# A change to a kernel

A Trainium2 kernel in raw Bass. Each change is traced through the code before it is run; then its result is given, and at the end why.

## The inputs

From the reference program:

~~~python
D_MODEL = 1024
BATCH = 1
SEQ = 256
DEPTH = 2
CHUNK = 64
HEAD_DIM = 64
SWA_HEADS = 8
SWA_KV_HEADS = 2
SWA_WINDOW = 128
WINDOW_CHUNKS = SWA_WINDOW // CHUNK
NUM_BUCKETS = 32
MAX_DISTANCE = 128
GLA_HEADS = 4
GLA_DK = 64
GLA_DV = 128
GLA_GATE_RANK = 16
GLA_GATE_TAU = 16.0
CONV_CH = 512
CONV_K = 3
BRANCH_WIDTH = 512
N_BRANCH = 3
MEM_LEN = 256
X_HEADS = 4
X_HEAD_DIM = D_MODEL // X_HEADS
DENSE_FF = 2816
N_EXPERTS = 8
TOP_K = 2
EXPERT_FF = 3584
MOE_BLOCK = 128
N_DENSE = (DEPTH + 1) // 2
N_MOE = DEPTH // 2
LN_EPS = 1e-5
DEEPNORM_ALPHA = (2 * DEPTH) ** 0.25
DEEPNORM_BETA = (8 * DEPTH) ** -0.25
IN_SPLITS = [SWA_HEADS * HEAD_DIM, SWA_KV_HEADS * HEAD_DIM, SWA_KV_HEADS * HEAD_DIM,
             GLA_HEADS * GLA_DK, GLA_HEADS * GLA_DK, GLA_HEADS * GLA_DV, GLA_HEADS * GLA_DV, GLA_GATE_RANK,
             CONV_CH, CONV_CH, CONV_CH,
             N_BRANCH * D_MODEL]
D_IN = sum(IN_SPLITS)
kernel_name = 'hybrid_gated_swa_gla_conv_moe_deepnorm'
~~~

The reference program's inputs, by name, type and shape:

~~~text
x: float32 [1, 256, 1024]
mem: float32 [1, 256, 1024]
w_in: float32 [2, 1024, 6928]
b_merge: float32 [2, 3, 1024]
attn_sink: float32 [2, 8]
rel_bias: float32 [32, 8]
w_alpha2: float32 [2, 16, 256]
b_alpha2: float32 [2, 256]
gla_gain: float32 [2, 512]
conv_w: float32 [2, 3, 512]
w_branch: float32 [2, 3, 512, 1024]
w_out: float32 [2, 1024, 1024]
ln1_g: float32 [2, 1024]
ln1_b: float32 [2, 1024]
w_xq: float32 [2, 1024, 1024]
w_xkv: float32 [2, 1024, 2048]
w_xo: float32 [2, 1024, 1024]
ln2_g: float32 [2, 1024]
ln2_b: float32 [2, 1024]
w_ff_gu: float32 [1, 1024, 5632]
w_ff_d: float32 [1, 2816, 1024]
w_router: float32 [1, 1024, 8]
b_router: float32 [1, 8]
w_e_gu: float32 [1, 8, 1024, 7168]
w_e_d: float32 [1, 8, 3584, 1024]
ln3_g: float32 [2, 1024]
ln3_b: float32 [2, 1024]
~~~

## The kernel

This version passes the check below. Parts that the changes do not touch are left out, as marked.

~~~python
from contextlib import ExitStack
import concourse.bass as bass
from concourse import mybir
F32 = mybir.dt.float32
F32R = mybir.dt.float32r
I32 = mybir.dt.int32
U32 = mybir.dt.uint32
ALU = mybir.AluOpType
ACT = mybir.ActivationFunctionType
AX = mybir.AxisListType
P = 128
DEPTH = 2
T = 256
TT = T // P
D = 1024
KD = D // P
CHUNK = 64
NC = T // CHUNK
BUCKETS = 32
SWA_HEADS = 8
PAIRS = 4
RANK = 16
BRANCH = 512
KB = BRANCH // P
FF = 2816
EXPERTS = 8
# ... lines 27 to 30 left out
REL = 192
UNIT = 2048
RAW = 6
SPLIT = 3
C_Q, C_K, C_V, C_BQ, C_BK, C_BV, C_BR, C_LR, C_CB, C_CC, C_CH, C_G = (
# ... lines 36 to 42 left out
class Plan:
    def __init__(self):
# ... lines 45 to 47 left out
        self.bank = {}
        self.before = {}
# ... lines 50 to 55 stand in the diff
            if banks is None:
# ... lines 57 to 62 left out
        self.bank[key] = got
    def unit(self, key, floats=UNIT, n=1, ring=0, banks=None):
        self.unit_no[key] = len(self.units)
        self.units.append((key, floats))
# ... lines 67 to 73 stand in the diff
        self.take(key, n, ring, banks)
# ... lines 75 to 83 stand in the diff
        p.unit((l, "bk"))
# ... lines 85 to 111 left out
        for half in range(2):
            for b in range(3):
                p.unit((l, "gate", half, b, 0))
# ... lines 115 to 128 stand in the diff
        p.unit((l, "xq", 2))
# ... lines 130 to 140 left out
        p.step((l, "xo", 3))
# ... lines 142 to 148 stand in the diff
                p.unit((l, "fu", n))
            for n in range(FF // 256):
                last = n == FF // 256 - 1
                p.unit((l, "fd", n), n=0)
                if n == 0:
                    p.take((l, "ffn"), 4, 4)
# ... lines 155 to 161 stand in the diff
    if not first:
# ... lines 163 to 187 left out
def hybrid_layers(nc, t, scratch, out):
    dense = plan_dense()
# ... lines 190 to 195 left out
    U0 = len(dense.units)
    S0 = route.steps
    ctx = ExitStack()
    with ctx:
        KIB = 1024
        base = (nc.sbuf_base + 63) // 64 * 64
        def at(name, shape, dt, off):
            return nc.alloc_sbuf_tensor_at(name, shape, dt, offset=base + int(off))
        def sem(name):
            return ctx.enter_context(nc.semaphore(name))
# ... lines 206 to 209 left out
        xT_hi = at("xT_hi", [P, KD, T], F32R, 104 * KIB)
        xT_lo = at("xT_lo", [P, KD, T], F32R, 112 * KIB)
# ... lines 212 to 217 stand in the diff
        cu = at("cu", [P, KB, T + 8], F32, A0 + 28 * KIB)
        cy = at("cy", [P, KB, T], F32, A0 + 33 * KIB)
        merged_hi = at("merged_hi", [P, KD, T], F32R, A0 + 24 * KIB)
        merged_lo = at("merged_lo", [P, KD, T], F32R, A0 + 32 * KIB)
# ... lines 222 to 224 left out
        gates = at("gates", [P, 2, 4, T], F32, A0 + 40 * KIB)
# ... lines 226 to 233 left out
        gla = at("gla", [P, TT, BRANCH], F32, A0 + 52.5 * KIB)
# ... lines 235 to 241 stand in the diff
        xprob = at("xprob", [P, 4, TT, T], F32, A0 + 48 * KIB)
# ... lines 243 to 248 stand in the diff
        hT_lo = at("hT_lo", [P, NF, T], F32R, A0 + 22 * KIB)
# ... lines 250 to 260 left out
        acc = at("acc", [P, TT, D], F32, 104 * KIB)
# ... lines 262 to 265 left out
        def small(name, shape, dt=F32):
            n = 1
            for s in shape[1:]:
                n *= s
            o = off[0]
            off[0] += (4 * n + 31) // 32 * 32
            return at(name, shape, dt, o)
        mats = small("mats", [P, 3, P])
        ident, later, earlier = (mats[:, i, :] for i in range(3))
        ones = small("ones", [P, P])
        ind = small("ind", [P, 4])
        bias = small("bias", [P, PAIRS, P])
# ... lines 278 to 284 stand in the diff
        w_rt_lo = small("w_rt_lo", [P, KD, EXPERTS], F32R)
# ... lines 286 to 290 left out
# ... lines 291 to 297 stand in the diff
# ... lines 298 to 319 left out
        onehot = at("onehot", [BUCKETS, REL], F32, A0)
        table = at("table", [BUCKETS, SWA_HEADS], F32, A0 + 1 * KIB)
        diag = at("diag", [SWA_HEADS, REL], F32, A0 + 2 * KIB)
        iota = at("iota", [P, P], F32, 118 * KIB)
        iota8 = at("iota8", [P, EXPERTS], F32, 118.5 * KIB)
        bank = [ctx.enter_context(nc.psum_tensor(f"bank{i}", [P, 512], F32)) for i in range(8)]
# ... lines 326 to 328 left out
        unit_done = sem("unit_done")
        step_done = sem("step_done")
        drained = [sem(f"drained{i}") for i in range(8)]
# ... lines 332 to 338 stand in the diff
        gain_loaded = sem("gain_loaded")
        zeroed = sem("zeroed")
        ln_loaded = sem("ln_loaded")
# ... lines 342 to 345 left out
        pool_link = sem("pool_link")
# ... lines 347 to 354 left out
        yb_ready = sem("yb_ready")
        state_ready = sem("state_ready")
        y_ready = sem("y_ready")
        gate_used = sem("gate_used")
        sum_ready = sem("sum_ready")
        var_ready = sem("var_ready")
# ... lines 361 to 366 stand in the diff
# ... lines 367 to 377 left out
        router_ready = sem("router_ready")
        picked_ready = sem("picked_ready")
# ... lines 380 to 385 stand in the diff
                return unit_done, dense.unit_no[key] + 1
            return step_done, dense.step_no[key] + 1
# ... lines 388 to 432 left out
        for i, (key, _) in enumerate(dense.units):
# ... lines 434 to 437 left out
        def _(sp):
# ... lines 439 to 477 left out
            sp.wait_ge(routed, 1)
            over = sp.value_load(ovi[0:1, 0:1], min_val=0, max_val=OVER)
            with sp.If(over > 0):
                with sp.Fori(0, OVER) as m:
# ... lines 482 to 488 stand in the diff
        def _(pool):
            links = [0]
            def link(ins):
                links[0] += 1
                ins.then_inc(pool_link, 1)
# ... lines 494 to 503 stand in the diff
# ... lines 504 to 513 left out
            pool.dma_start(scratch.rearrange("(h i r) -> h i r", h=SWA_HEADS, i=CHUNK),
                           diag[:, :].unsqueeze(1).to_broadcast((SWA_HEADS, CHUNK, REL))).then_inc(bias_out, 16)
            pool.wait_ge(bias_out, 16)
            for g in range(2):
                src = bass.AP(scratch.tensor, scratch.offset + 4 * g * CHUNK * REL + CHUNK - 1,
                              [[REL - 1, CHUNK], [CHUNK * REL, PAIRS], [1, P]])
                load(bias[64 * g:64 * g + 64, :, :], src, bias_loaded)
# ... lines 521 to 560 stand in the diff
                links[0] += 1
                ins.then_inc(act_link, 1)
                act.wait_ge(act_link, links[0])
            def round_until(n):
                for u in range(split[0], min(n, U0)):
                    act.wait_ge(raw_loaded[u % RAW], raw_target[u])
                    if u >= SPLIT:
                        act.wait_ge(unit_done, u - SPLIT + 1)
                    f = dense.units[u][1]
                    act.activation(w_hi[:, u % SPLIT, 0:f], raw[:, u % RAW, 0:f], ACT.Copy).then_inc(hi_ready, 1)
                split[0] = max(split[0], n)
            def ready(key):
                round_until(dense.before[key] + SPLIT)
                act.wait_ge(*product(key))
            def done(ins, key, i=0):
# ... lines 576 to 591 stand in the diff
                    ready((l, "q", n))
                    src = pb((l, "q", n))[:, :].rearrange("p (t c i) -> p t c i", t=2, c=NC)
                    act.activation(q_bd[0:64, 2 * n:2 * n + 2, :, 0:64], src[0:64], ACT.Copy, scale=CHUNK ** -0.5)
                    done(act.activation(q_bd[64:P, 2 * n:2 * n + 2, :, 64:P], src[64:P], ACT.Copy,
                                        scale=CHUNK ** -0.5), (l, "q", n))
                ready((l, "bv", 0))
                done(act.activation(bv[:, :, 0:256], pb((l, "bv", 0))[:, :], ACT.Copy), (l, "bv", 0))
                ready((l, "z"))
                link(act.activation(kdec[:, 0, :, :], pb((l, "z"))[:, :], ACT.Abs))
                link(act.activation(kdec[:, 0, :, :], kdec[:, 0, :, :], ACT.Exp, scale=-1.0))
                act.activation(log_a[:, :, :], kdec[:, 0, :, :], ACT.Ln, bias=1.0).then_inc(log1p_ready, 1)
# ... lines 603 to 629 left out
                for half in range(2):
                    for b in range(3):
                        n = (l * 2 + half) * 3 + b
                        if n % 6 >= 2 or l:
                            act.wait_ge(gate_used, n - 1)
                        for i in range(2):
                            key = (l, "gate", half, b, i)
                            ready(key)
                            for j in range(2):
                                tile = b * KD + 4 * half + 2 * i + j
# ... lines 640 to 651 stand in the diff
# ... lines 652 to 675 left out
# ... lines 676 to 683 stand in the diff
                        if n >= 2:
# ... lines 685 to 692 stand in the diff
            def x_hi(r, use0):
                for i in range(2):
                    act.wait_ge(step_done, r)
                    act.activation(xe_hi[:, 4 * i:4 * i + 4, :], bank[i][:, :], ACT.Copy).then_inc(drained[i], 1)
# ... lines 697 to 734 left out
            for i in range(2):
                act.activation(xe_hi[:, 4 * i:4 * i + 4, :], bank[i][:, :], ACT.Copy).then_inc(drained[i], 1)
# ... lines 737 to 740 left out
# ... lines 741 to 747 stand in the diff
            links = [0]
            def link(ins):
                links[0] += 1
                ins.then_inc(dve_link, 1)
                dve.wait_ge(dve_link, links[0])
            def rest_until(n):
                for u in range(split[0], min(n, U0)):
                    dve.wait_ge(hi_ready, u + 1)
                    f = dense.units[u][1]
# ... lines 757 to 764 stand in the diff
            def pb(key, i=0):
                return bank[dense.bank[key][i][0]]
# ... lines 767 to 812 stand in the diff
# ... lines 813 to 950 left out
                done(dve.tensor_tensor(cy[:, 2:4, :], pb(key)[:, :].rearrange("p (c t) -> p c t", c=2), cy[:, 2:4, :],
                                       ALU.mult), key)
# ... lines 953 to 959 stand in the diff
                        key = (l, "branch", half, br_no)
# ... lines 961 to 965 left out
                        if br_no == 0:
# ... lines 967 to 970 left out
                            for i in range(2):
                                b, m = dense.bank[key][i]
# ... lines 973 to 1003 stand in the diff
                    dve.tensor_reduce(xmx[:, h, :], pb(key)[:, :].rearrange("p (t m) -> p t m", t=TT), AX.X, ALU.max,
                                      negate=True).then_inc(xmax_ready, 1)
                def xattn_prob(h):
                    dve.wait_ge(xexp_ready, 4 * l + h + 1)
                    link(dve.reciprocal(xrec[:, h, :], xsum[:, h, :]))
                    dve.sem_inc(drained[dense.bank[(l, "xs", h)][0][0]], 1)
# ... lines 1010 to 1024 left out
                xattn_max(3)
# ... lines 1026 to 1038 stand in the diff
                    b, m = dense.bank[(l, "fg", n)][0]
# ... lines 1040 to 1045 left out
                    src = fprod[:, n % 2, :].rearrange("p (k t) -> p k t", k=2)
# ... lines 1047 to 1062 stand in the diff
            dve.tensor_tensor(lg[:, :, :], bank[4][:, 0:TT * EXPERTS].rearrange("p (t e) -> p t e", t=TT),
                              b_rt[:, :].unsqueeze(1).to_broadcast((P, TT, EXPERTS)), ALU.add).then_inc(drained[4], 1)
# ... lines 1065 to 1175 left out
            with dve.If(over > 0):
                with dve.Fori(0, OVER) as m:
# ... lines 1178 to 1185 stand in the diff
                pe.matmul(dst, l_hi, r_hi, start=first, stop=False)
# ... lines 1187 to 1192 left out
            def begin(key):
# ... lines 1194 to 1196 left out
                hi, lo = weights(key)
# ... lines 1198 to 1219 stand in the diff
            def begin_step(key):
                await_banks(pe, dense.bank[key])
            def after(key, i=0):
                b, n = dense.bank[key][i]
                pe.wait_ge(drained[b], n + 1)
            def transposes(key, src, k0):
                begin_step(key)
                for k in range(2):
                    for i in range(TT):
# ... lines 1229 to 1249 stand in the diff
                    toks = slice(CHUNK * w, CHUNK * w + P)
                    for k in range(KD):
# ... lines 1252 to 1257 stand in the diff
                token_form((l, "bk"), xT_hi, xT_lo)
# ... lines 1259 to 1267 left out
                for c in range(NC):
# ... lines 1269 to 1273 left out
                    last.then_inc(step_done, 1)
# ... lines 1275 to 1280 stand in the diff
                    last = pe.matmul(dst, lrT[0:RANK + 1, P * i:P * i + P], alpha2[0:RANK + 1, l, :], start=True, stop=True)
                last.then_inc(step_done, 1)
# ... lines 1283 to 1345 left out
                for half in range(2):
                    for b in range(3):
# ... lines 1348 to 1351 left out
                        if half == 0 and b == 1:
# ... lines 1353 to 1374 stand in the diff
# ... lines 1375 to 1418 left out
                for h in range(4):
# ... lines 1420 to 1434 stand in the diff
                for n in range(FF // 256):
                    pe.wait_ge(h_ready, n + 1)
                    hi, lo = (w.rearrange("p (k n) -> p k n", k=2) for w in begin((l, "fd", n)))
                    for k in range(2):
                        kk = 2 * n + k
                        for i in range(TT):
                            toks = slice(P * i, P * i + P)
                            for h in range(2):
                                cols = slice(512 * h, 512 * h + 512)
# ... lines 1444 to 1452 stand in the diff
# ... lines 1453 to 1563 left out
    mats = np.stack([np.eye(P), (same & (n[:, None] > n[None, :])) / 16.0, n[:, None] < n[None, :]])
    ind = np.zeros((P, 4))
# ... lines 1566 to 1569 left out
    half, exact = BUCKETS // 2, BUCKETS // 4
# ... lines 1571 to 1573 left out
    onehot = np.zeros((BUCKETS, REL))
    onehot[bucket, np.arange(len(rel))] = 1.0
# ... lines 1576 to 1580 left out
def kernel(**inputs):
# ... lines 1582 to 1585 left out
# ... lines 1586 to 1591 stand in the diff
# ... lines 1592 to 1596 left out
~~~

## The check

Each version is built for the chip and then run in the instruction-level simulator with its race detector on. The run must end, and the outputs must be finite and agree with the reference within bounds. A version can fail by a data race, a semaphore race, a deadlock, NaN or inf, wrong values, a read of memory that it has not written, or a refusal by the build. The simulator fills memory that was never written with NaN and refuses most reads of bytes that still belong to an earlier tile. The race detector takes semaphore waits and drains, with what follows from them, as order. Queue order serves between TensorE's matmuls and transposes, except in the row-tile case below; on another engine it does not order a compute instruction's write after an earlier compute instruction's read, whatever the distance. It also counts as data races, when nothing orders them, two engines on one PSUM bank and 32-partition quadrant, reads included; two matmuls from different row tiles of one tiling mode into one bank and quadrant; and two Pool instructions in which different Q7 cores both read or both write the same 16 partitions, the cores being counted from each operand's start partition. A wait on an engine's compute instruction covers its earlier compute instructions. Most reads of SBUF or PSUM bytes last written under another tensor's name are refused, padding included.

## Change 1, to the kernel above

~~~diff
--- before.py
+++ after.py
@@ -50,6 +50,7 @@
         self.used = [0] * 8
         self.steps = 0
         self.ring = {0: 0, 4: 0}
+        self.rounded = {}
     def take(self, key, n, ring, banks=None):
         got = []
         for i in range(n):
@@ -67,7 +68,9 @@
         self.before[key] = len(self.units)
         if n:
             self.take(key, n, ring, banks)
-    def step(self, key, n=1, ring=4, banks=None):
+    def step(self, key, n=1, ring=4, banks=None, rounded=False):
+        if rounded:
+            self.rounded[key] = len(self.rounded) + 1
         self.step_no[key] = self.steps
         self.steps += 1
         self.before[key] = len(self.units)
@@ -75,9 +78,11 @@
 def plan_dense():
     p = Plan()
     for i in range(4):
-        p.step(("xT", 0, 0, i))
+        p.step(("xT", 0, 0, i), rounded=True)
     for l in range(DEPTH):
         p.unit((l, "kv"), n=2)
+        if l == 0:
+            p.step("bias")
         p.unit((l, "q", 0))
         p.unit((l, "q", 1))
         p.unit((l, "lr"), floats=KD * RANK)
@@ -115,14 +120,15 @@
                 p.unit((l, "gate", half, b, 1))
                 p.unit((l, "branch", half, b), n=2)
         for n in range(4):
+            p.step((l, "memT", n), rounded=True)
+        for n in range(4):
             p.unit((l, "out", n))
-            p.step((l, "memT", n))
         for n in range(4):
             p.unit((l, "xk", n))
+        for i in range(4):
+            p.step(("xT", l, 1, i), rounded=True)
         for n in range(4):
             p.unit((l, "xv", n))
-        for i in range(4):
-            p.step(("xT", l, 1, i))
         p.unit((l, "xq", 0))
         p.unit((l, "xq", 1))
         p.step((l, "xs", 0))
@@ -142,7 +148,7 @@
         for n in range(4):
             p.unit((l, "xw", n))
         for i in range(4):
-            p.step(("xT", l, 2, i))
+            p.step(("xT", l, 2, i), rounded=True)
         if l == 0:
             for n in range(FF // 256):
                 p.unit((l, "fg", n))
@@ -155,7 +161,7 @@
             p.unit_no[(l, "ffn")] = p.unit_no[(l, "fd", FF // 256 - 1)]
             p.before[(l, "ffn")] = len(p.units)
             for i in range(4):
-                p.step(("xT", 1, 0, i))
+                p.step(("xT", 1, 0, i), rounded=True)
     return p
 def plan_expert(first):
     p = Plan()
@@ -212,6 +218,7 @@
         A0 = 120 * KIB
         y_hi = at("y_hi", [P, 3, KB, T], F32R, A0)
         y_lo = at("y_lo", [P, 3, KB, T], F32R, A0 + 12 * KIB)
+        gain = at("gain", [P, BRANCH], F32, A0 + 20 * KIB)
         q_bd = at("q_bd", [P, PAIRS, NC, P], F32, A0 + 24 * KIB)
         prob = at("prob", [P, NC, PAIRS, P], F32, A0 + 32 * KIB)
         cc = at("cc", [P, KB, T], F32, A0 + 24 * KIB)
@@ -235,7 +242,7 @@
         msum = at("msum", [P, 4, T], F32, A0 + 64.5 * KIB)
         memT_hi = at("memT_hi", [P, KD, T], F32R, A0)
         memT_lo = at("memT_lo", [P, KD, T], F32R, A0 + 8 * KIB)
-        mem_tok = at("mem_tok", [P, TT, D], F32, A0 + 16 * KIB)
+        mem_tok = at("mem_tok", [P, TT, D], F32, A0 + 48 * KIB)
         xkT = at("xkT", [P, KD, T], F32, A0 + 24 * KIB)
         xv = at("xv", [P, TT, D], F32, A0 + 32 * KIB)
         xqT = at("xqT", [P, KD, T], F32, A0 + 40 * KIB)
@@ -243,6 +250,7 @@
         xprobT = at("xprobT", [P, 4, TT, T], F32, A0 + 64 * KIB)
         xoT_hi = at("xoT_hi", [P, KD, T], F32R, A0)
         xoT_lo = at("xoT_lo", [P, KD, T], F32R, A0 + 8 * KIB)
+        xn = at("xn", [P, 4, 2, T], F32, A0 + 48 * KIB)
         ln_gb = at("ln_gb", [P, 2, D], F32, A0 + 56 * KIB)
         NF = FF // P
         hT_hi = at("hT_hi", [P, NF, T], F32R, A0)
@@ -278,7 +286,6 @@
         sink = small("sink", [P, DEPTH, PAIRS])
         w_conv = small("w_conv", [P, DEPTH, 3, KB])
         b_gate = small("b_gate", [P, DEPTH, 3 * KD])
-        gain = small("gain", [P, BRANCH])
         alpha2 = small("alpha2", [P, DEPTH, T])
         w_rt = small("w_rt", [P, KD, EXPERTS])
         w_rt_hi = small("w_rt_hi", [P, KD, EXPERTS], F32R)
@@ -291,7 +298,8 @@
         sk = small("sk", [P, NC, PAIRS])
         dec = small("dec", [P, 2, NC])
         ms = small("ms", [P, TT, 4])
-        stats = small("stats", [P, TT, 2, 6])
+        ln_f = small("ln_f", [P, 2, 3 * DEPTH, KD])
+        stats = small("stats", [P, TT, 4, 6])
         mv = small("mv", [P, TT, 2])
         rstd = small("rstd", [P, TT])
         nmr = small("nmr", [P, TT])
@@ -332,7 +340,7 @@
         x_loaded = sem("x_loaded")
         const_loaded = sem("const_loaded")
         bias_in = sem("bias_in")
-        bias_mm = sem("bias_mm")
+        mats_loaded = sem("mats_loaded")
         bias_diag = sem("bias_diag")
         bias_out = sem("bias_out")
         bias_loaded = sem("bias_loaded")
@@ -361,6 +369,9 @@
         sqrt_ready = sem("sqrt_ready")
         scale_ready = sem("scale_ready")
         act_normed = sem("act_normed")
+        dve_normed = sem("dve_normed")
+        rounded = sem("rounded")
+        merged_ready = sem("merged_ready")
         ln_dve = sem("ln_dve")
         ln_pool = sem("ln_pool")
         xmax_ready = sem("xmax_ready")
@@ -380,6 +391,7 @@
         routed = sem("routed")
         xtok_ready = sem("xtok_ready")
         out_sent = sem("out_sent")
+        CONSTS = 16 * 12
         block = ctx.enter_context(nc.Block())
         def product(key):
             if key in dense.unit_no:
@@ -482,7 +494,7 @@
                     e = sp.value_load(ovi[0:1, bass.ds(m + 1, 1)], min_val=0, max_val=EXPERTS - 1)
                     expert(m + EXPERTS, e)
             for i in range(TT):
-                sp.wait_ge(ln_dve if i == 0 else ln_pool, 3 * DEPTH)
+                sp.wait_ge(*((ln_dve, 1) if i == 0 else (ln_pool, 3 * DEPTH)))
                 sp.dma_start(out[0, i * P:(i + 1) * P, :], x[:, i, :]).then_inc(out_sent, 16)
             sp.wait_ge(out_sent, 16 * TT)
         @block.gpsimd
@@ -494,10 +506,10 @@
                 pool.wait_ge(pool_link, links[0])
             def load(dst, src, s=const_loaded):
                 pool.dma_start(dst, src).then_inc(s, 16)
-            load(mats[:, :, :], t["c_mats"].rearrange("i p n -> p i n"))
-            load(ind[:, :], t["c_ind"])
             load(table[:, :], t["rel_bias"], bias_in)
             load(onehot[:, :], t["c_onehot"], bias_in)
+            load(ind[:, :], t["c_ind"])
+            load(ln_f[:, :, :, :].rearrange("p a n k -> p (a n k)"), t["ln_f"].rearrange("p a n k -> p (a n k)"))
             load(alpha2[0:RANK, :, :], t["w_alpha2"].rearrange("l r n -> r l n"))
             load(alpha2[RANK:RANK + 1, :, :], t["b_alpha2"].rearrange("(o l) n -> o l n", o=1))
             load(w_conv[:, :, :, :].rearrange("p l k c -> p (l k c)"),
@@ -521,40 +533,47 @@
             def zero_offdiagonal(l):
                 if l:
                     pool.wait_ge(*product(("xT", 1, 0, 0)))
-                else:
-                    pool.wait_ge(bias_mm, 1)
                 link(pool.memset(q_bd[0:64, :, :, 64:P].rearrange("p a b n -> p (a b) n"), 0.0))
                 link(pool.memset(q_bd[64:P, :, :, 0:64].rearrange("p a b n -> p (a b) n"), 0.0))
                 link(pool.memset(state[0:64, :, :, P:T].rearrange("p a b n -> p (a b) n"), 0.0))
                 pool.memset(state[64:P, :, :, 0:P].rearrange("p a b n -> p (a b) n"), 0.0).then_inc(zeroed, 1)
                 pool.wait_ge(zeroed, l + 2)
-            def layer_norm(n, g, b, l, free):
-                pool.wait_ge(*free)
-                pool.dma_start(ln_gb[:, 0, :], g[l:l + 1, :].to_broadcast((P, D))).then_inc(ln_loaded, 16)
-                pool.dma_start(ln_gb[:, 1, :], b[l:l + 1, :].to_broadcast((P, D))).then_inc(ln_loaded, 16)
+            def load_gains(n):
+                l, w = divmod(n, 3)
+                for i, v in enumerate((f"ln{w + 1}_g", f"ln{w + 1}_b")):
+                    pool.dma_start(ln_gb[:, i, :], t[v][l:l + 1, :].to_broadcast((P, D))).then_inc(ln_loaded, 16)
+            def gain_and_bias(i):
+                link(pool.tensor_tensor(x[:, i, :], x[:, i, :], ln_gb[:, 0, :], ALU.mult))
+                return pool.tensor_tensor(x[:, i, :], x[:, i, :], ln_gb[:, 1, :], ALU.add)
+            def layer_norm(n, transposed):
+                load_gains(n)
                 pool.wait_ge(ln_loaded, 32 * (n + 1))
-                pool.wait_ge(act_normed, n + 1)
-                link(pool.tensor_tensor(x[:, 1, :], x[:, 1, :], ln_gb[:, 0, :], ALU.mult))
-                pool.tensor_tensor(x[:, 1, :], x[:, 1, :], ln_gb[:, 1, :], ALU.add).then_inc(ln_pool, 1)
+                pool.wait_ge(*product(transposed + (3,)))
+                link(gain_and_bias(0))
+                gain_and_bias(1).then_inc(ln_pool, 1)
                 pool.wait_ge(ln_pool, n + 1)
             for l in range(DEPTH):
+                zero_offdiagonal(l)
+                load(gain[:, :], t["gla_gain"][l:l + 1, :].to_broadcast((P, BRANCH)), gain_loaded)
                 if l:
-                    pool.wait_ge(yb_ready, 1)
-                load(gain[:, :], t["gla_gain"][l:l + 1, :].to_broadcast((P, BRANCH)), gain_loaded)
-                zero_offdiagonal(l)
-                pool.wait_ge(*product((l, "branch", 1, 2)))
+                    layer_norm(2, ("xT", 1, 0))
+                pool.wait_ge(*product((l, "ybT", 1)))
                 pool.dma_start(mem_tok[:, :, :], t["mem"].rearrange("o (t p) d -> p (o t) d", p=P))\
                     .then_inc(mem_loaded, 16)
-                layer_norm(3 * l, t["ln1_g"], t["ln1_b"], l, product((l, "branch", 1, 2)))
-                layer_norm(3 * l + 1, t["ln2_g"], t["ln2_b"], l, (ln_dve, 3 * l + 1))
-                if l == 0:
-                    layer_norm(2, t["ln3_g"], t["ln3_b"], l, (ln_dve, 2))
+                pool.wait_ge(*product((l, "branch", 1, 2)))
+                layer_norm(3 * l, ("xT", l, 1))
+                layer_norm(3 * l + 1, ("xT", l, 2))
             pool.wait_ge(step_done, route.step_no["logits"] + 1)
             load(iota[:, :], t["c_iota"][0:1, :].to_broadcast((P, P)), late_loaded)
             load(iota8[:, :], t["c_iota"][0:1, 0:EXPERTS].to_broadcast((P, EXPERTS)), late_loaded)
-            layer_norm(5, t["ln3_g"], t["ln3_b"], 1, (ln_dve, 5))
+            load_gains(3 * DEPTH - 1)
+            pool.wait_ge(ln_loaded, 32 * 3 * DEPTH)
+            pool.wait_ge(act_normed, 6 * DEPTH)
+            gain_and_bias(1).then_inc(ln_pool, 1)
+            pool.wait_ge(ln_pool, 3 * DEPTH)
         @block.scalar
         def _(act):
+            act.dma_start(mats[:, :, :], t["c_mats"].rearrange("i p n -> p i n")).then_inc(mats_loaded, 16)
             split = [0]
             links = [0]
             def link(ins):
@@ -576,16 +595,35 @@
                 ins.then_inc(drained[dense.bank[key][i][0]], 1)
             def pb(key, i=0):
                 return bank[dense.bank[key][i][0]]
-            def normalize(n):
+            def normalize(n, src=x):
                 act.wait_ge(var_ready, n + 1)
                 act.activation(rstd[:, :], nmr[:, :], ACT.Sqrt).then_inc(sqrt_ready, 1)
                 act.wait_ge(scale_ready, n + 1)
-                act.activation(x[:, 1, :], x[:, 1, :], ACT.Identity, scale=rstd[:, 1:2], bias=nmr[:, 1:2])\
-                   .then_inc(act_normed, 1)
+                for h in range(2):
+                    cols = slice(512 * h, 512 * h + 512)
+                    act.activation(x[:, 1, cols], src[:, 1, cols], ACT.Identity, scale=rstd[:, 1:2], bias=nmr[:, 1:2])\
+                       .then_inc(act_normed, 1)
+            def round_product(key, dst, ahead=SPLIT):
+                round_until(dense.before[key] + ahead)
+                act.wait_ge(*product(key))
+                i = key[-1]
+                act.activation(dst[:, 2 * i:2 * i + 2, :], pb(key)[:, :].rearrange("p (k t) -> p k t", k=2), ACT.Copy)\
+                   .then_inc(rounded, 1)
+            def normalized_features(l, w, n, ahead=SPLIT):
+                for i in range(4):
+                    key = ("xT", l, w, i)
+                    round_until(dense.before[key] + ahead)
+                    act.wait_ge(*product(key))
+                    for k in range(2):
+                        kk = 2 * i + k
+                        ins = act.activation(xn[:, i, k, :], pb(key)[:, T * k:T * k + T], ACT.Identity,
+                                             scale=ln_f[:, 0, n, kk:kk + 1], bias=ln_f[:, 1, n, kk:kk + 1])
+                    ins.then_inc(rounded, 1)
+            for i in range(4):
+                round_product(("xT", 0, 0, i), xT_hi, ahead=2)
+            act.wait_ge(const_loaded, CONSTS)
             for l in range(DEPTH):
                 ready((l, "kv"))
-                if l == 0:
-                    act.wait_ge(bias_mm, 1)
                 done(act.activation(vwin[:, :, :], pb((l, "kv"), 1)[:, 0:3 * P], ACT.Copy), (l, "kv"), 1)
                 act.wait_ge(zeroed, l + 2)
                 for n in range(2):
@@ -640,12 +678,14 @@
                                 ins = act.activation(gates[:, n % 2, 2 * i + j, :], pb(key)[:, T * j:T * j + T],
                                                      ACT.Sigmoid, bias=b_gate[:, l, tile:tile + 1])
                             done(ins, key)
-                round_until(dense.before[(l, "memT", 3)] + SPLIT)
+                for n in range(4):
+                    round_product((l, "memT", n), memT_hi)
+                round_until(dense.before[(l, "out", 3)] + SPLIT)
+                normalize(3 * l)
                 for n in range(4):
                     ready((l, "xk", n))
                     done(act.activation(xkT[:, 2 * n:2 * n + 2, :], pb((l, "xk", n))[:, :], ACT.Copy), (l, "xk", n))
-                    if n == 1:
-                        normalize(3 * l)
+                normalized_features(l, 1, 3 * l)
                 for n in range(4):
                     ready((l, "xv", n))
                     done(act.activation(xv[:, :, 256 * n:256 * n + 256], pb((l, "xv", n))[:, :], ACT.Copy), (l, "xv", n))
@@ -676,8 +716,9 @@
                 xattn_scores(3)
                 xattn_probT(2)
                 xattn_probT(3)
-                round_until(dense.before[(l, "xw", 3)] + SPLIT)
+                round_until(dense.before[(l, "xw", 3)] + 2)
                 normalize(3 * l + 1)
+                normalized_features(l, 2, 3 * l + 1, ahead=2)
                 if l == 0:
                     for n in range(FF // 256):
                         ready((l, "fg", n))
@@ -685,8 +726,10 @@
                             act.wait_ge(h_ready, n - 1)
                         done(act.activation(fsilu[:, n % 2, :], pb((l, "fg", n))[:, :], ACT.Silu)
                              , (l, "fg", n))
-                    round_until(dense.before[(l, "ffn")] + SPLIT)
+                    round_until(dense.before[(l, "ffn")] + 2)
                     normalize(2)
+                    normalized_features(1, 0, 2, ahead=2)
+            round_until(U0)
             act.wait_ge(top_ready, 1)
             act.activation(wts[:, :, 1], wts[:, :, 1], ACT.Exp).then_inc(exp_top, 1)
             HF = FF // 256
@@ -741,7 +784,7 @@
             with act.If(over > 0):
                 with act.Fori(0, OVER) as m:
                     expert(m + EXPERTS)
-            normalize(5)
+            normalize(5, acc)
         @block.vector
         def _(dve):
             split = [0]
@@ -757,8 +800,8 @@
                     dve.tensor_tensor(w_lo[:, u % SPLIT, 0:f], raw[:, u % RAW, 0:f],
                                       w_hi[:, u % SPLIT, 0:f].bitcast(F32), ALU.subtract).then_inc(lo_ready, 1)
                 split[0] = max(split[0], n)
-            def ready(key):
-                rest_until(dense.before[key] + SPLIT)
+            def ready(key, ahead=SPLIT):
+                rest_until(dense.before[key] + ahead)
                 dve.wait_ge(*product(key))
             def done(ins, key, i=0):
                 ins.then_inc(drained[dense.bank[key][i][0]], 1)
@@ -767,46 +810,59 @@
             def split_to(hi, lo, src):
                 link(dve.tensor_copy(hi, src))
                 return dve.tensor_tensor(lo, src, hi.bitcast(F32), ALU.subtract)
-            def feature_split(l, w):
+            def rest_of(key, hi, lo, ahead=SPLIT):
+                ready(key, ahead)
+                dve.wait_ge(rounded, dense.rounded[key])
+                i = key[-1]
+                done(dve.tensor_tensor(lo[:, 2 * i:2 * i + 2, :], pb(key)[:, :].rearrange("p (k t) -> p k t", k=2),
+                                       hi[:, 2 * i:2 * i + 2, :].bitcast(F32), ALU.subtract), key)
+            def split_features(l, w, ahead=SPLIT):
                 for i in range(4):
                     key = ("xT", l, w, i)
-                    ready(key)
-                    src = pb(key)[:, :].rearrange("p (k t) -> p k t", k=2)
-                    done(split_to(xT_hi[:, 2 * i:2 * i + 2, :], xT_lo[:, 2 * i:2 * i + 2, :], src), key)
-            def layer_norm(n, src):
+                    ready(key, ahead)
+                    dve.wait_ge(rounded, dense.rounded[key])
+                    done(split_to(xT_hi[:, 2 * i:2 * i + 2, :], xT_lo[:, 2 * i:2 * i + 2, :], xn[:, i, :, :]), key)
+            def layer_norm(n, parts, src=x):
                 for i in range(TT):
-                    for h in range(2):
-                        link(dve.bn_stats(stats[:, i, h, :], src[:, i, 512 * h:512 * h + 512]))
-                for i in range(TT):
-                    link(dve.bn_aggr(mv[:, i, :], stats[:, i, :, :].rearrange("p a b -> p (a b)")))
+                    ins = dve.bn_aggr(mv[:, i, :], stats[:, i, 0:parts, :].rearrange("p a b -> p (a b)"))
+                link(ins)
                 dve.tensor_scalar(nmr[:, :], mv[:, :, 1], LN_EPS, None, ALU.add).then_inc(var_ready, 1)
                 dve.wait_ge(sqrt_ready, n + 1)
                 link(dve.reciprocal(rstd[:, :], rstd[:, :]))
                 dve.scalar_tensor_tensor(out=nmr[:, :], in0=mv[:, :, 0], scalar=-1.0, in1=rstd[:, :],
                                          op0=ALU.mult, op1=ALU.mult).then_inc(scale_ready, 1)
-                link(dve.tensor_scalar(x[:, 0, :], src[:, 0, :], mv[:, 0, 0:1], rstd[:, 0:1], ALU.subtract, ALU.mult))
-                dve.wait_ge(ln_loaded, 32 * (n + 1))
-                link(dve.tensor_tensor(x[:, 0, :], x[:, 0, :], ln_gb[:, 0, :], ALU.mult))
-                dve.tensor_tensor(x[:, 0, :], x[:, 0, :], ln_gb[:, 1, :], ALU.add).then_inc(ln_dve, 1)
-            def add_residual(key, n):
-                ready(key)
+                for h in range(2):
+                    cols = slice(512 * h, 512 * h + 512)
+                    dve.tensor_scalar(x[:, 0, cols], src[:, 0, cols], mv[:, 0, 0:1], rstd[:, 0:1], ALU.subtract, ALU.mult)\
+                       .then_inc(dve_normed, 1)
+            def add_residual(key, n, ahead=SPLIT):
+                ready(key, ahead)
                 dst = x[:, :, 256 * n:256 * n + 256]
                 done(dve.scalar_tensor_tensor(out=dst, in0=dst, scalar=ALPHA,
                                               in1=pb(key)[:, :].rearrange("p (t n) -> p t n", t=TT),
                                               op0=ALU.mult, op1=ALU.add), key)
+                b, m = dense.bank[key][0]
+                dve.wait_ge(drained[b], m + 1)
+                for i in range(TT):
+                    ins = dve.bn_stats(stats[:, i, n, :], x[:, i, 256 * n:256 * n + 256])
+                link(ins)
             link(dve.memset(lrT[0:32, :], 1.0))
-            dve.wait_ge(bias_mm, 1)
-            dve.tensor_copy(diag[:, :], bank[7][0:SWA_HEADS, 0:REL]).then_inc(bias_diag, 1)
-            feature_split(0, 0)
-            dve.wait_ge(const_loaded, 16 * 12)
-            dve.wait_ge(zeroed, 1)
-            link(dve.tensor_copy(w_rt_hi[:, :, :], w_rt[:, :, :]))
-            dve.tensor_tensor(w_rt_lo[:, :, :], w_rt[:, :, :], w_rt_hi[:, :, :].bitcast(F32), ALU.subtract)\
-               .then_inc(router_ready, 1)
+            for i in range(4):
+                rest_of(("xT", 0, 0, i), xT_hi, xT_lo, ahead=2)
             for l in range(DEPTH):
                 key = (l, "kv")
                 ready(key)
                 done(dve.tensor_copy(kT[:, :], pb(key)[:, 0:T]), key)
+                if l == 0:
+                    ready("bias")
+                    done(dve.tensor_copy(diag[:, :], pb("bias")[0:SWA_HEADS, 0:REL]), "bias")
+                    b, m = dense.bank["bias"][0]
+                    dve.wait_ge(drained[b], m + 1)
+                    dve.sem_inc(bias_diag, 1)
+                    dve.wait_ge(const_loaded, CONSTS)
+                    link(dve.tensor_copy(w_rt_hi[:, :, :], w_rt[:, :, :]))
+                    dve.tensor_tensor(w_rt_lo[:, :, :], w_rt[:, :, :], w_rt_hi[:, :, :].bitcast(F32), ALU.subtract)\
+                       .then_inc(router_ready, 1)
                 key = (l, "lr")
                 ready(key)
                 done(dve.tensor_copy(lr[:, :, :], pb(key)[:, 0:TT * RANK].rearrange("p (t r) -> p t r", t=TT)), key)
@@ -953,7 +1009,7 @@
                 b, n = dense.bank[key][0]
                 dve.wait_ge(drained[b], n + 1)
                 split_to(y_hi[:, 2, :, :], y_lo[:, 2, :, :], cy[:, :, :]).then_inc(y_ready, 1)
-                dve.wait_ge(y_ready, 3 * l + 1)
+                dve.wait_ge(y_ready, l + 1)
                 for half in range(2):
                     for br_no in range(3):
                         n = (l * 2 + half) * 3 + br_no
@@ -973,31 +1029,28 @@
                                 dve.wait_ge(drained[b], m + 1)
                             dve.sem_inc(gate_used, 1)
                             continue
-                        g = gates[:, n % 2, :, :]
                         for i in range(2):
-                            gi = gates[:, n % 2, 2 * i:2 * i + 2, :]
-                            done(dve.tensor_tensor(gi, pb(key, i)[:, :].rearrange("p (c t) -> p c t", c=2), gi, ALU.mult),
+                            g = gates[:, n % 2, 2 * i:2 * i + 2, :]
+                            m_i = msum[:, 2 * i:2 * i + 2, :]
+                            done(dve.tensor_tensor(g, pb(key, i)[:, :].rearrange("p (c t) -> p c t", c=2), g, ALU.mult),
                                  key, i)
-                        for i in range(2):
                             b, m = dense.bank[key][i]
                             dve.wait_ge(drained[b], m + 1)
-                        dve.tensor_tensor(msum[:, :, :], msum[:, :, :], g, ALU.add).then_inc(gate_used, 1)
-                        dve.wait_ge(gate_used, n + 1)
-                    split_to(merged_hi[:, 4 * half:4 * half + 4, :], merged_lo[:, 4 * half:4 * half + 4, :], msum[:, :, :])\
-                        .then_inc(y_ready, 1)
-                    dve.wait_ge(y_ready, 3 * l + 2 + half)
+                            link(dve.tensor_tensor(m_i, m_i, g, ALU.add))
+                            if br_no == 2:
+                                k = 4 * half + 2 * i
+                                split_to(merged_hi[:, k:k + 2, :], merged_lo[:, k:k + 2, :], m_i).then_inc(merged_ready, 1)
+                                dve.wait_ge(merged_ready, 4 * l + 2 * half + i + 1)
+                        dve.sem_inc(gate_used, 1)
+                for n in range(4):
+                    rest_of((l, "memT", n), memT_hi, memT_lo)
+                if l:
+                    dve.wait_ge(ln_pool, 3)
                 for n in range(4):
                     add_residual((l, "out", n), n)
-                    key = (l, "memT", n)
-                    ready(key)
-                    done(split_to(memT_hi[:, 2 * n:2 * n + 2, :], memT_lo[:, 2 * n:2 * n + 2, :],
-                                  pb(key)[:, :].rearrange("p (k t) -> p k t", k=2)), key)
-                rest_until(dense.before[(l, "xk", 1)] + SPLIT)
-                b, n = dense.bank[(l, "out", 3)][0]
-                dve.wait_ge(drained[b], n + 1)
-                layer_norm(3 * l, x)
+                layer_norm(3 * l, 4)
+                split_features(l, 1)
                 rest_until(dense.before[(l, "xv", 3)] + SPLIT)
-                feature_split(l, 1)
                 def xattn_max(h):
                     key = (l, "xs", h)
                     ready(key)
@@ -1026,13 +1079,11 @@
                 xattn_prob(3)
                 for h in range(1, 4):
                     xattn_out(h)
+                dve.wait_ge(ln_pool, 3 * l + 1)
                 for n in range(4):
-                    add_residual((l, "xw", n), n)
-                b, n = dense.bank[(l, "xw", 3)][0]
-                dve.wait_ge(drained[b], n + 1)
-                rest_until(dense.before[("xT", l, 2, 3)] + SPLIT)
-                layer_norm(3 * l + 1, x)
-                feature_split(l, 2)
+                    add_residual((l, "xw", n), n, ahead=2 if n == 3 else SPLIT)
+                layer_norm(3 * l + 1, 4)
+                split_features(l, 2, ahead=2)
                 if l:
                     continue
                 for n in range(FF // 256):
@@ -1047,16 +1098,20 @@
                     split_to(hT_hi[:, 2 * n:2 * n + 2, :], hT_lo[:, 2 * n:2 * n + 2, :], src).then_inc(h_ready, 1)
                     dve.wait_ge(h_ready, n + 1)
                 key = (l, "ffn")
-                ready(key)
+                ready(key, 2)
+                dve.wait_ge(ln_pool, 2)
                 for i in range(TT):
                     for h in range(2):
                         dst = x[:, i, 512 * h:512 * h + 512]
                         done(dve.scalar_tensor_tensor(out=dst, in0=dst, scalar=ALPHA, in1=pb(key, 2 * i + h)[:, :],
                                                       op0=ALU.mult, op1=ALU.add), key, 2 * i + h)
-                for b, n in dense.bank[key]:
-                    dve.wait_ge(drained[b], n + 1)
-                layer_norm(2, x)
-                feature_split(1, 0)
+                        b, n = dense.bank[key][2 * i + h]
+                        dve.wait_ge(drained[b], n + 1)
+                        ins = dve.bn_stats(stats[:, i, h, :], dst)
+                link(ins)
+                layer_norm(2, 2)
+                split_features(1, 0, ahead=2)
+            rest_until(U0)
             dve.wait_ge(ln_pool, 3 * DEPTH - 1)
             split_to(xtok_hi[:, :, :], xtok_lo[:, :, :], x[:, :, :]).then_inc(xtok_ready, 1)
             dve.wait_ge(step_done, route.step_no["logits"] + 1)
@@ -1178,8 +1233,15 @@
                     expert(m + EXPERTS)
             dve.drain().then_inc(sum_ready, 1)
             dve.wait_ge(sum_ready, 1)
-            link(dve.tensor_copy(x[:, :, :], acc[:, :, :]))
-            layer_norm(5, x)
+            for i in range(TT):
+                for h in range(2):
+                    ins = dve.bn_stats(stats[:, i, h, :], acc[:, i, 512 * h:512 * h + 512])
+            link(ins)
+            layer_norm(5, 2, acc)
+            dve.wait_ge(dve_normed, 6 * DEPTH)
+            dve.wait_ge(ln_loaded, 32 * 3 * DEPTH)
+            link(dve.tensor_tensor(x[:, 0, :], x[:, 0, :], ln_gb[:, 0, :], ALU.mult))
+            dve.tensor_tensor(x[:, 0, :], x[:, 0, :], ln_gb[:, 1, :], ALU.add).then_inc(ln_dve, 1)
         @block.tensor
         def _(pe):
             def product3(dst, l_hi, l_lo, r_hi, r_lo, first, last):
@@ -1198,22 +1260,26 @@
                 return hi, lo
             def pb(key, i=0):
                 return bank[dense.bank[key][i][0]]
-            def feature_form(key, a_hi, a_lo, kt=KD, tiles=2):
+            def feature_form(key, a_hi, a_lo, kt=KD, tiles=2, by_tile=None):
                 hi, lo = begin(key)
                 hi, lo = (w.rearrange("p (k n) -> p k n", k=kt) for w in (hi, lo))
                 for n in range(tiles):
                     dst = pb(key, n // 2)[:, T * (n % 2):T * (n % 2) + T]
                     for k in range(kt):
+                        if by_tile and n == 0 and k % 2 == 0:
+                            by_tile(k // 2)
                         wh, wl = hi[:, k, P * n:P * n + P], lo[:, k, P * n:P * n + P]
                         last = product3(dst, wh, wl, a_hi[:, k, :], a_lo[:, k, :], k == 0, k == kt - 1)
                 last.then_inc(unit_done, 1)
-            def token_form(key, a_hi, a_lo):
+            def token_form(key, a_hi, a_lo, by_tile=None):
                 hi, lo = (w.rearrange("p (k n) -> p k n", k=KD) for w in begin(key))
                 cols = hi.shape[2]
                 for i in range(TT):
                     dst = pb(key)[:, cols * i:cols * i + cols]
                     for k in range(KD):
                         toks = slice(P * i, P * i + P)
+                        if by_tile and i == 0 and k % 2 == 0:
+                            by_tile(k // 2)
                         last = product3(dst, a_hi[:, k, toks], a_lo[:, k, toks], hi[:, k, :], lo[:, k, :],
                                         k == 0, k == KD - 1)
                 last.then_inc(unit_done, 1)
@@ -1229,21 +1295,21 @@
                         last = pe.transpose(pb(key)[:, T * k + P * i:T * k + P * i + P],
                                             src[:, i, P * (k0 + k):P * (k0 + k) + P], ident)
                 last.then_inc(step_done, 1)
-            def x_to_features(l, w):
+            def x_to_features(l, w, n=None):
                 for i in range(4):
+                    if n is not None and i % 2 == 0:
+                        pe.wait_ge(dve_normed, 2 * n + i // 2 + 1)
+                        pe.wait_ge(act_normed, 2 * n + i // 2 + 1)
                     transposes(("xT", l, w, i), x, 2 * i)
-            pe.wait_ge(bias_in, 32)
-            pe.matmul(bank[7][0:SWA_HEADS, 0:REL], table[:, :], onehot[:, :], start=True, stop=True).then_inc(bias_mm, 1)
-            pe.wait_ge(bias_diag, 1)
             pe.wait_ge(x_loaded, 16)
-            pe.wait_ge(const_loaded, 16 * 12)
+            pe.wait_ge(mats_loaded, 16)
             x_to_features(0, 0)
             for l in range(DEPTH):
-                for i in range(4):
-                    after(("xT", l, 0, i))
                 key = (l, "kv")
                 hi, lo = (w.rearrange("p (k n) -> p k n", k=KD) for w in begin(key))
                 for k in range(KD):
+                    if k % 2 == 0:
+                        after(("xT", l, 0, k // 2))
                     product3(pb(key)[:, 0:T], hi[:, k, 0:P], lo[:, k, 0:P], xT_hi[:, k, :], xT_lo[:, k, :],
                              k == 0, k == KD - 1)
                 for w in range(3):
@@ -1252,6 +1318,11 @@
                         last = product3(pb(key, 1)[:, P * w:P * w + P], xT_hi[:, k, toks], xT_lo[:, k, toks],
                                         hi[:, k, P:2 * P], lo[:, k, P:2 * P], k == 0, k == KD - 1)
                 last.then_inc(unit_done, 1)
+                if l == 0:
+                    begin_step("bias")
+                    pe.wait_ge(bias_in, 32)
+                    pe.matmul(pb("bias")[0:SWA_HEADS, 0:REL], table[:, :], onehot[:, :], start=True, stop=True)\
+                      .then_inc(step_done, 1)
                 feature_form((l, "q", 0), xT_hi, xT_lo)
                 feature_form((l, "q", 1), xT_hi, xT_lo)
                 token_form((l, "lr"), xT_hi, xT_lo)
@@ -1275,6 +1346,7 @@
                 token_form((l, "bv", 0), xT_hi, xT_lo)
                 key = (l, "z")
                 begin_step(key)
+                pe.wait_ge(const_loaded, CONSTS)
                 after((l, "lrT"))
                 for i in range(TT):
                     dst = pb(key)[:, T * i:T * i + T]
@@ -1353,22 +1425,19 @@
                             after((l, "ybT", 0))
                             after((l, "ybT", 1))
                         if half == 0 and b == 2:
-                            pe.wait_ge(y_ready, 3 * l + 1)
+                            pe.wait_ge(y_ready, l + 1)
                         feature_form((l, "branch", half, b), y_hi[:, b], y_lo[:, b], kt=KB, tiles=4)
-                pe.wait_ge(y_ready, 3 * l + 3)
                 pe.wait_ge(mem_loaded, 16 * (l + 1))
                 for n in range(4):
-                    token_form((l, "out", n), merged_hi, merged_lo)
                     transposes((l, "memT", n), mem_tok, 2 * n)
                 for n in range(4):
-                    after((l, "memT", n))
+                    token_form((l, "out", n), merged_hi, merged_lo,
+                               (lambda k: pe.wait_ge(merged_ready, 4 * l + k + 1)) if n == 0 else None)
                 for n in range(4):
-                    feature_form((l, "xk", n), memT_hi, memT_lo)
+                    feature_form((l, "xk", n), memT_hi, memT_lo, by_tile=(lambda k: after((l, "memT", k))) if n == 0 else None)
+                x_to_features(l, 1, 3 * l)
                 for n in range(4):
                     token_form((l, "xv", n), memT_hi, memT_lo)
-                pe.wait_ge(ln_dve, 3 * l + 1)
-                pe.wait_ge(ln_pool, 3 * l + 1)
-                x_to_features(l, 1)
                 for i in range(4):
                     after(("xT", l, 1, i))
                 def xattn_scores(h):
@@ -1420,15 +1489,13 @@
                     after((l, "xo", h))
                 for n in range(4):
                     token_form((l, "xw", n), xoT_hi, xoT_lo)
-                pe.wait_ge(ln_dve, 3 * l + 2)
-                pe.wait_ge(ln_pool, 3 * l + 2)
-                x_to_features(l, 2)
-                for i in range(4):
-                    after(("xT", l, 2, i))
+                x_to_features(l, 2, 3 * l + 1)
                 if l:
+                    for i in range(4):
+                        after(("xT", l, 2, i))
                     continue
                 for n in range(FF // 256):
-                    feature_form((l, "fg", n), xT_hi, xT_lo)
+                    feature_form((l, "fg", n), xT_hi, xT_lo, by_tile=(lambda k: after(("xT", l, 2, k))) if n == 0 else None)
                     feature_form((l, "fu", n), xT_hi, xT_lo)
                 key = (l, "ffn")
                 await_banks(pe, dense.bank[key])
@@ -1444,9 +1511,7 @@
                                 last = product3(pb(key, 2 * i + h)[:, :], hT_hi[:, kk, toks], hT_lo[:, kk, toks],
                                                 hi[:, k, cols], lo[:, k, cols], kk == 0, kk == NF - 1)
                     last.then_inc(unit_done, 1)
-                pe.wait_ge(ln_dve, 3)
-                pe.wait_ge(ln_pool, 3)
-                x_to_features(1, 0)
+                x_to_features(1, 0, 2)
             b, n = route.bank["logits"][0]
             pe.wait_ge(drained[b], n)
             pe.wait_ge(router_ready, 1)
@@ -1586,6 +1651,8 @@
     arrays = {name: np.ascontiguousarray(inputs[name]) for name in _INS}
     arrays["conv_w"] = np.ascontiguousarray(arrays["conv_w"].reshape(DEPTH, 3, KB, P).transpose(3, 0, 1, 2))
     arrays["b_merge"] = np.ascontiguousarray(arrays["b_merge"].reshape(DEPTH, 3 * KD, P).transpose(2, 0, 1))
+    arrays["ln_f"] = np.ascontiguousarray(np.stack([
+        np.stack([arrays[f"ln{w}_{v}"] for w in (1, 2, 3)], 1).reshape(3 * DEPTH, KD, P) for v in "gb"]).transpose(3, 0, 1, 2))
     arrays.update(shape_constants())
     t = {name: nc.dram_tensor(name, a.shape, mybir.dt.from_np(a.dtype), kind="ExternalInput").ap()
          for name, a in arrays.items()}
~~~

### Trace

1. Hunks in diff order.
- `Plan` gains `rounded`. The plan adds step `"bias"` and reorders `memT`, `out`, `xk`, `xT(l,1)` and `xv`.
- `gain` moves to A0+20 KiB and `mem_tok` to A0+48 KiB. `xn` is new at A0+48 KiB. `ln_f` is new and `stats` grows to four parts.
- Semaphores: `bias_mm` goes; `mats_loaded`, `dve_normed`, `rounded` and `merged_ready` come. `CONSTS` is 192.
- sync: the output waits change to `(ln_dve, 1)` and `(ln_pool, 6)`.
- gpsimd: `ln_f` is loaded in place of `mats`. `layer_norm` is now gain and bias over both halves of x, after the transposes. The n=2 call moves to the start of layer 1.
- scalar: loads `mats`, rounds products, normalizes by column half, and writes `xn`.
- vector: `rest_of`, `split_features`, statistics per residual piece, merging per pair of tiles.
- tensor: finer waits (`by_tile`) and transposes that start on `dve_normed`/`act_normed`.
- host: builds `ln_f`.

2. Does the constant count still hold? The `mats` load leaves `const_loaded` and the `ln_f` load joins it, so 12 loads and 192 stay equal. PE waits `mats_loaded` 16 before the first transposes and `CONSTS` before `z`. ACT waits `CONSTS` before any `ln_f` read. Each name is loaded before its first read.

3. Bias step. PE writes `pb("bias")` after `bias_in` 32. DVE waits the step, copies to `diag`, waits its own drained count, then does `sem_inc(bias_diag, 1)`. In plan and PE order, `kv` is followed by `bias`. DVE handles them in the same order and ACT drains kv's second bank, so no cycle appears.
The removed `bias_mm` wait guarded `zero_offdiagonal(0)`. `q_bd` starts at 24 KiB while `onehot`, `table` and `diag` lie below 3 KiB. The offset of `state` is left out.

4. `gain` bytes: 512×4 = 2 KiB, so A0+20..22 KiB. `y_lo` spans 12..24 KiB and its branch 2 starts at 20. The conv split writes branch 2 late on DVE; the lines with the gain read are left out. In layer 1 the DMA follows `pool.wait_ge(*product(("xT", 1, 0, 0)))`. `hT_hi` spans 0..22 KiB, and its last matmul reads precede that step on PE, whose completion covers them.

5. `mem_tok`: 2×1024×4 = 8 KiB, so 48..56 KiB. `gla` is 2×512×4 = 4 KiB from 52.5, so 52.5..56.5 KiB. The DMA waits `product((l, "ybT", 1))`, after which PE has read all of `gla`. `gates` ends at 48. Some other owners of 48..52.5 are left out.

6. `xn`: 4×2×256×4 = 8 KiB, 48..56 KiB. In `normalized_features(l, 1, …)` ACT has waited for all memT transposes, so `mem_tok` is dead. `xprob` is written later, after scores that need xT, which needs DVE's reads of `xn`. Each `split_features` tile waits `dense.rounded[key]`. ACT's order is xT(0,0), memT, xT(l,1), xT(l,2), xT(1,0); the plan numbers them the same way.

7. Normalization counts. `act_normed` and `dve_normed` rise by 2 per norm. PE waits 2n+1 for i=0 and 2n+2 for i=2. Columns 0..511 are tiles i=0,1, so the halves match. At the end, n=5 gives 12 = 6·DEPTH. `ln_dve` rises once, and sync waits 1.

8. x itself. Pool's `gain_and_bias` waits the last transpose step, so PE is done reading x and both normalized halves are complete. DVE waits `ln_pool` 3l+1 before the xw residual, 2 before ffn and 3 before layer 1's out residual. The x accesses are ordered.

9. `merged_ready` rises 4 per layer: 4l+1..4l+4. PE waits 4l+k+1 for k=0..3 in `out` 0. `y_ready` now rises once per layer among the printed increments, and its waits are l+1. `memT_hi` at 0..8 KiB overlays y; ACT writes it after the memT step, behind all branch matmuls on PE. These close.

10. `ln_gb`: 2×1024×4 = 8 KiB, A0+56..64 KiB. For n=0 the load follows `branch,1,2`, and gla is finished. For n=1 it follows `ln_pool` 1, with the same pool reader. What about n=2? It formerly ran at the end of layer 0, and PE waited `ln_pool` 3 before `x_to_features(1, 0)`, so nothing of layer 1 could begin first. Now PE calls `x_to_features(1, 0, 2)` on the normed counts alone, and pool runs `layer_norm(2, ("xT", 1, 0))` beside layer 1.

11. Which layer 1 tensors share those bytes? `gla[:, 1, 384:512]` starts at 52.5+2+1.5 = 56 KiB and ends at 56.5. `ln_gb[:, 0, 0:128]` is 56..56.5 KiB. So 512 bytes per partition coincide, under different names. Layer 1 must rewrite `gla`, since `ybT` is made from it each layer.

12. Is that rewrite ordered after pool's read of `ln_gb`? Pool's layer 1 signals are `zeroed` 3 and `gain_loaded` 32, both tied to instructions issued before `load_gains(2)`; then `ln_loaded`, `pool_link` and `ln_pool` 3. ACT waits `zeroed` l+2, which covers pool's compute only through the memsets. DVE's visible wait for pool is `if l: dve.wait_ge(ln_pool, 3)`, placed after the branches and memT, long after `gla`. PE's `mem_loaded` 32 wait is also after the branches.
Could a PE, ACT or DVE chain imply it? None of their printed waits ahead of `gla` takes a pool event later than the gain load. The GLA lines themselves are left out but unchanged, and the old order made a wait on `ln_pool` there unnecessary.

13. Effect. Pool reads `ln_gb[:, 0]` in two multiplies after two DMAs and four transpose steps, while the other engines go on into kv, q and GLA. The Trainium skill's overview says engines run in parallel and meet only through semaphores. The write to `gla` therefore has no order against the DMA write or the pool read. If it came between the DMA write and the pool read, pool would read another name's bytes; with pool's few microseconds of work it more likely comes later, which still leaves a write after an unordered read. Tensors between 56.5 and 64 KiB are left out and might meet it sooner.

14. Weighing. The printed counts, constants, bank order and x accesses hold. The moved third norm leaves `ln_gb` live inside layer 1 over 512 bytes of `gla`, with no printed wait between them. A data race is expected on any schedule; a stale-name read is possible only if `gla` is early. The remaining doubt is a wait in the omitted GLA lines.

Verdict before the run: it fails with a data race (chance of passing: 23 in 100).

### Result

The version failed with a data race.

~~~text
RaceCondition: Single-core race (core 0)
WRITE(bv_71) without proper synchronization with prior op READ(ln_gb_90) which is Pool instruction #51, but this WRITE is only synchronized with Pool instructions through #45.
Prior Instruction I-1256 :  PL TensorTensor wait:S[pool_link]>=14 out=[dt.float32@x_52_set+1024:[[2048, 128], [1, 1024]]] in=[dt.float32@x_52_set+1024:[[2048, 128], [1, 1024]], dt.float32@ln_gb_90_set:[[2048, 128], [1, 1024]]] op=AluOpType.mult  update:S[pool_link]++1
Current Instruction I-1835 : ACT Activation wait:S[unit_done]>=93 out=[dt.float32@bv_71_set:[[1024, 128], [512, 2], [1, 256]]] in=[dt.float32@bank1_set:[[512, 128], [1, 512]], 0, 1, 0] func=ActivationFunctionType.Copy  update:S[drained1]++1
~~~

## Trying a fix

Steps 10 and 12 found it, though `bv` meets it before step 11's `gla`: I-1835, ACT's layer 1 copy, is ordered only through Pool #45; #51, I-1256, still reads `ln_gb`. ACT must await `ln_pool` 3; DVE's same wait moves forward for likely neighbours.

~~~diff
--- before.py
+++ after.py
@@ -634,4 +634,6 @@
                                         scale=CHUNK ** -0.5), (l, "q", n))
                 ready((l, "bv", 0))
+                if l:
+                    act.wait_ge(ln_pool, 3)
                 done(act.activation(bv[:, :, 0:256], pb((l, "bv", 0))[:, :], ACT.Copy), (l, "bv", 0))
                 ready((l, "z"))
@@ -866,4 +868,6 @@
                 key = (l, "lr")
                 ready(key)
+                if l:
+                    dve.wait_ge(ln_pool, 3)
                 done(dve.tensor_copy(lr[:, :, :], pb(key)[:, 0:TT * RANK].rearrange("p (t r) -> p t r", t=TT)), key)
                 key = (l, "bk")
@@ -1045,6 +1049,4 @@
                 for n in range(4):
                     rest_of((l, "memT", n), memT_hi, memT_lo)
-                if l:
-                    dve.wait_ge(ln_pool, 3)
                 for n in range(4):
                     add_residual((l, "out", n), n)
~~~

The third `ln_pool` increment comes from Pool's last gain-and-bias instruction, so both waits cover every read of that `ln_gb` load. Pool reaches it from the `xT` steps and its own loads, all independent of layer 1's ACT and DVE work, so no cycle arises. No bytes move and no count changes. The risk is a second race later in layer 1 or in the final norm, hidden so far by this stop. Chance of passing: 80 in 100.

The patched version passed the check.

The run confirms that no race, deadlock or wrong value remains in the check; the patched version was not run on a chip. The ACT wait cures the reported race. The DVE wait, moved ahead of the `lr` copy for neighbours guessed in left-out lines, was not tested alone and may order more than needed: DVE's layer 1 work from that copy on now comes after Pool's third norm.

## Why change 1 failed

Bytes may pass to another tensor only when the new write is ordered after the old tensor's last use; between compute instructions of two engines, as here, that means directly or through a chain of waits or drains. Before the change, PE's `pe.wait_ge(ln_pool, 3)` ahead of the layer 1 transposes gave that order: every layer 1 product came after the norm's last addition. A chip could give wrong values too: by the Trainium skill's overview engines meet only through semaphores, so a late Pool would multiply by `bv` values.

The trace in hindsight. The forecast was right about the kind of failure and its source. Step 12, and what step 10 says of the third norm's move, decide the case. Step 10's "nothing of layer 1 could begin first" is too wide: before the change ACT's `round_until(dense.before[(l, "ffn")] + SPLIT)` already rounded layer 1's first weights ahead of that norm, and it was layer 1's products that had to wait. Steps 11 to 13 named `gla` as the tensor written over `ln_gb`; the message names `bv`, which step 13 left open as a tensor in the unprinted range. Steps 12 and 13 rested on left-out GLA lines, and "pool's few microseconds of work" was a guess. The `gla` overlap of 512 bytes per partition remains in the patched version, where its writes are likely ordered behind the `bv` copy or the DVE wait; those lines are not printed.

To carry over. When a change takes the reads of a buffer, such as a norm's gain and bias, off the path that gates later work, list every tensor that shares bytes with the buffer, and check that its next write on each engine is ordered, by its own wait or through a chain, after the buffer's last read.
